# A change to a kernel

A Trainium2 kernel in raw Bass. Each change is traced through the code before it is run; then its result is given, and at the end why.

## The inputs

From the reference program:

~~~python
D_MODEL = 1024
BATCH = 1
SEQ = 512
DEPTH = 1
GRID_W = 64
CTX_LEN = 256
MIX_WIDTH = D_MODEL
FOURIER_HEAD_DIM = 64
FOURIER_WIDTH = MIX_WIDTH // 4
FOURIER_HEADS = FOURIER_WIDTH // FOURIER_HEAD_DIM
SSD_WIDTH = MIX_WIDTH - FOURIER_WIDTH
SSD_HEAD_DIM = 64
SSD_HEADS = SSD_WIDTH // SSD_HEAD_DIM
SSD_GROUPS = 4
SSD_STATE = 128
GROUP_STATE = SSD_GROUPS * SSD_STATE
CONV_WIDTH = 3
CHUNK = 128
D_FF = 2816
N_MOD = 9
MACARON_WEIGHT = 0.5
EPS = 1e-6
CONV_DIM = GROUP_STATE + SSD_WIDTH + GROUP_STATE
PROJ_WIDTH = FOURIER_WIDTH + SSD_WIDTH + CONV_DIM + 2 * SSD_HEADS
DEPTH_2 = 2
HEAD_DIM = 64
BLOCK = 128
ROPE_THETA = 10000.0
FOX_HEADS = 8
DSA_HEADS = 8
IDX_HEADS = 4
IDX_DIM = 64
DSA_TOPK_MAX = 256
RET_HEADS = 8
SWA_Q_HEADS = 8
SWA_KV_HEADS = 2
SWA_WINDOW = 128
N_BRANCH = 4
BRANCH_WIDTH = 8 * HEAD_DIM
N_IN = sum(COL_SIZES)
_drawn_inputs = setup_inputs
def setup_inputs(seed=0):
    out = dict(first_inputs(seed))
    for name, value in second_inputs(seed + 1).items():
        if name != "x":
            out[name + "_2"] = value
    return out
def setup_inputs(seed=0):
    import zlib
    import numpy as np
    out = dict(_drawn_inputs(seed))
    spreads = {}
    factors = {'conv_b': 2.938,
     'd_skip': 3.075,
     'forget_bias_2': 40.416,
     'ret_norm_2': 6.945,
     'attn_sinks_2': 97.107,
     'ffn_norm_2': 3.054,
     'conv_b_2': 5.849,
     'final_norm_2': 21.71}
    for name, (base, spread) in spreads.items():
        noise = np.random.default_rng([zlib.crc32(name.encode()), seed]).standard_normal(out[name].shape)
        drawn = base * np.exp(spread * noise) if base else spread * noise
        out[name] = jnp.asarray(drawn.astype(out[name].dtype))
    for name, factor in factors.items():
        out[name] = (out[name] * factor).astype(out[name].dtype)
    return out
~~~

## The kernel

This version passes the check below. Parts that the changes do not touch are left out, as marked.

~~~python
from contextlib import ExitStack
import numpy as np
import concourse.bass as bass
from concourse import mybir
F32 = mybir.dt.float32
F32R = mybir.dt.float32r
ALU = mybir.AluOpType
ACT = mybir.ActivationFunctionType
AX = mybir.AxisListType
D = 1024
L = 512
LC = 256
FF = 2816
NH = 12
# ... lines 15 to 20 left out
def plan():
    s = []
    def fm(key, pieces):
        s.append((key, tuple(pieces), 0, 8, sum(p[3] for p in pieces)))
# ... lines 25 to 27 left out
    def tm(key, pieces):
        n = sum(p[3] for p in pieces)
        if 8 * n <= CAP:
            s.append((key, tuple(pieces), 0, 8, n))
        else:
            s.append((key, tuple(pieces), 0, 4, n))
            s.append((key, tuple(pieces), 4, 4, n))
    def ffn(n, g_name, g_at, u_name, u_at, d_name, i):
        for g in range(2):
# ... lines 37 to 39 left out
            for m in range(8):
                s.append((n, ((d_name, i, 128 * m, 128),), 11 * g, 6, 128))
                s.append((n, ((d_name, i, 128 * m, 128),), 11 * g + 6, 5, 128))
# ... lines 43 to 52 left out
    for l in range(2):
        w2 = "w_in_2"
        def branch(n):
# ... lines 56 to 58 left out
            for m in range(0, 8, 2):
                if n > 0:
                    cols("gt", w2, l, GT + 1024 * n + 128 * m, 256)
                s.append(("br", (("w_branch_2", (l, n), 128 * m, 256),), 0, 4, 256))
# ... lines 63 to 88 left out
def offsets(stream):
    at, where, out = 0, {}, []
    for _, pieces, k0, nk, nc_ in stream:
# ... lines 92 to 95 left out
        out.append(where[k])
# ... lines 97 to 162 left out
    def do(self, fn, after=(), inc=True):
# ... lines 164 to 172 left out
def flat(x):
# ... lines 174 to 178 left out
    for y in x:
        yield from flat(y)
# ... lines 181 to 191 left out
class Ring:
    def __init__(self, aps):
        self.slots, self.i = [Slot(a) for a in aps], 0
    def take(self):
        for _ in self.slots:
            s = self.slots[self.i % len(self.slots)]
            self.i += 1
            if not s.out:
                s.out = True
                return s
        raise AssertionError("all slots of a ring are held")
def chain(*gens):
    for g in gens:
        yield from g
def program(nc, WS, AW, XT, CT, FW, PR, CN, OUT):
    STREAM = plan()
    OFF, _ = offsets(STREAM)
    ctx = ExitStack()
    names = [0]
    def sbuf(stack, shape, dt=F32):
        names[0] += 1
        return stack.enter_context(nc.sbuf_tensor(f"b{names[0]}", shape, dt))
    with ctx:
        def sem(n):
            return ctx.enter_context(nc.semaphore(n))
        P = Eng(nc.tensor, sem("s_pe"))
        A = Eng(nc.scalar, sem("s_act"))
        V = Eng(nc.vector, sem("s_dve"))
        G = Eng(nc.gpsimd, sem("s_pool"))
        S = Eng(nc.sync, sem("s_sp"))
# ... lines 222 to 226 left out
        def pool(fn, after):
            return G.do(fn, [after, G.now()])
        def dma(eng, out, in_, after=()):
            k = didx[0] % ND
            didx[0] += 1
            eng.wait([after, (dsem[k], dcount[k])] if dcount[k] else after)
            dcount[k] += 16
            eng.e.dma_start(out, in_).then_inc(dsem[k], 16)
            return (dsem[k], dcount[k])
        raw = [sbuf(ctx, [128, CAP]) for _ in range(NR)]
        whi = [sbuf(ctx, [128, CAP], F32R) for _ in range(NS)]
        wlo = [sbuf(ctx, [128, CAP], F32R) for _ in range(NS)]
        X = sbuf(ctx, [128, 8, L])
        HH = sbuf(ctx, [128, 8, L], F32R)
        HL = sbuf(ctx, [128, 8, L], F32R)
        par = sbuf(ctx, [128, NPAR])
        mod = sbuf(ctx, [128, 72, 2])
        gn = sbuf(ctx, [128, 9, 8])
        cc = sbuf(ctx, [128, 8, 2])
        io = sbuf(ctx, [128, 256])
# ... lines 247 to 253 stand in the diff
        PY = Ring(PSt[6:8])
        def pv(name, i=0, n=1):
            return par[:, PAT[name] + i:PAT[name] + i + n]
        st = {"dma": 0, "split": 0, "use": 0}
        raw_tok, raw_free, split_tok, split_free = {}, [[] for _ in range(NR)], {}, [[] for _ in range(NS)]
        def pump_dma(limit):
            while st["dma"] < min(limit, len(STREAM)):
                c = st["dma"]
                _, _, _, nk, n = STREAM[c]
                k = c % NR
                S.wait(raw_free[k])
                S.e.dma_start(raw[k][:, 0:nk * n],
                              WS[OFF[c]:OFF[c] + 128 * nk * n].rearrange("(p f) -> p f", p=128)).then_inc(rsem[k], 16)
                raw_tok[c] = (rsem[k], 16 * (c // NR + 1))
                st["dma"] += 1
        def pump_split(limit):
            while st["split"] < min(limit, len(STREAM)):
                c = st["split"]
                _, _, _, nk, n = STREAM[c]
                r, k, w = c % NR, c % NS, nk * n
# ... lines 274 to 283 left out
        def next_w(key):
# ... lines 285 to 287 left out
            _, _, k0, nk, n = STREAM[c]
# ... lines 289 to 291 left out
            w.tok = split_tok[c]
            w.hi = whi[w.k][:, 0:nk * n].rearrange("p (t n) -> p t n", t=nk)
            w.lo = wlo[w.k][:, 0:nk * n].rearrange("p (t n) -> p t n", t=nk)
            return w
        def done_w(w, tok):
            split_free[w.k] = [tok]
        def barrier():
            t = [e.now() for e in (P, A, V, G) if e.n] + [(dsem[k], dcount[k]) for k in range(ND) if dcount[k]]
            for e in (P, A, V, G):
                e.wait(t)
            return t
        bg = {"gen": None, "rate": 0.0, "due": 0.0}
        def tick(us):
            if pending:
                pending.pop(0)()
            gen = bg["gen"]
            if gen is None:
                return
            bg["due"] += us * bg["rate"]
            while bg["due"] >= 1.0:
                bg["due"] -= 1.0
# ... lines 313 to 319 stand in the diff
        def run(fore, back=(), rate=0.0):
            back = iter(back)
            bg.update(gen=back, rate=rate, due=0.0)
            for _ in fore:
# ... lines 324 to 329 stand in the diff
            t = None
            for k in ks:
                a = after(k)
                for n, (u, v) in enumerate(((0, 0), (0, 1), (1, 0))):
                    begin, end = first and k == ks[0] and n == 0, k == ks[-1] and n == 2
                    t = P.do(lambda e: e.matmul(ps, lhs(k)[u], rhs(k)[v], start=begin, stop=last and end),
                             [a, ps_free if begin else None], inc=end)
                if k != ks[-1]:
                    tick(3 * ps.shape[-1] / 2400.0)
            tick(3 * ps.shape[-1] / 2400.0)
            return t
        def fm_tile(key, nk, src, rdy, N):
            b, k = PS.take(), 0
            while k < nk:
                w = next_w(key)
                t = mm3(b[:, 0:N], b.free, lambda i: (w.hi[:, i - k, :], w.lo[:, i - k, :]), src,
                        list(range(k, k + w.nk)), lambda i: [w.tok, rdy[i]], k == 0, k + w.nk == nk)
                done_w(w, t)
                k += w.nk
            return b, t
        def lin_fm(key, count, src, rdy, N, evac, nk=8):
# ... lines 351 to 354 left out
        def lin_tm(key, count, src, rdy, nb, evac):
            for c in range(count):
                banks, k = [PS.take() for _ in range(nb)], 0
                while k < 8:
# ... lines 359 to 371 left out
        def split(hi, lo, x, after, scale=1.0):
# ... lines 373 to 379 left out
        class Norm:
            def __init__(self, N, n=8):
                self.b, self.N, self.n, self.i, self.held = PY.take(), N, n, 0, None
            def add(self, tile, tok):
                q = T.take()
# ... lines 385 to 397 left out
            def finish(self, scale=1.0 / D):
# ... lines 399 to 401 left out
                a, a2 = rsqrt(s[:, 0:N], self.b[:, 0:N], scale, [self.p, s.free])
                self.b.free = [a]
                return s, a2
        def prenorm(tiles, toks, N, gain, shift, free, out, HH, HL, nr=None):
# ... lines 406 to 411 left out
            for i in range(8):
                q = T.take()
# ... lines 414 to 426 left out
                out.append(o)
# ... lines 428 to 430 left out
        def addnorm(dst, dtoks, tiles, toks, N, gain, nr, out):
            r, t = nr.finish()
            for i in range(8):
                q = T.take()
                v = V.do(lambda e: e.scalar_tensor_tensor(q[:, 0:N], tiles[i], gain(i), r[:, 0:N],
                                                          ALU.mult, ALU.mult), [t, m_tok, toks[i], q.free])
                add = lambda e: e.tensor_tensor(dst[i], dst[i], q[:, 0:N], ALU.add)
                v2 = pool(add, [v, dtoks[i]]) if i % 2 else V.do(add, [v, dtoks[i]])
                q.free = [v2]
                out.append(v2)
                if i == 7:
                    r.free = [v]
                yield
        def src_of(hi, lo, N):
            return lambda k: (hi[:, k, 0:N], lo[:, k, 0:N])
        hsrc = src_of(HH, HL, L)
        d0 = dma(A, par[:, :], PR)
        d1 = dma(A, io[:, :], CN[:, 0:256])
        d2 = dma(A, X[:, :, :], XT.rearrange("p (t n) -> p t n", t=8))
        c_tok = [d1]
        e_tok = V.do(lambda e: e.memset(eps[:, :], 1e-6))
        i_tok = V.do(lambda e: e.tensor_copy(idr[:, :], io[:, 0:12]), [d1])
        m_tok = []
        cat = [A.do(lambda e: e.activation(cc[:, :, 0], pv("c", 0, 8), ACT.Silu), [d0]),
               A.do(lambda e: e.activation(cc[:, :, 1], pv("cctx", 0, 8), ACT.Silu), [d0])]
        mt = [None] * 9
        def ada(ring, blocks):
            pend, todo = [], [(n, kp) for n in blocks for kp in range(4)]
            def load():
                if todo:
                    n, kp = todo.pop(0)
                    s = ring.take()
# ... lines 463 to 468 stand in the diff
                    b = PS.take()
                for k in range(2):
                    p = P.do(lambda e: e.matmul(b[0:2, :], cc[:, 2 * kp + k, :], s[:, 512 * k:512 * k + 512],
                                                start=(kp == 0 and k == 0), stop=(kp == 3 and k == 1)),
                             [tk, cat, b.free], inc=k == 1)
                s.free = [p]
                load()
                if kp == 3:
                    q = T.take()
                    a = A.do(lambda e: e.activation(q[0:2, :], b[0:2, :], ACT.Copy), [p, q.free])
                    b.free = [a]
                    yield
                    b = PS.take()
                    for i in range(4):
                        p = P.do(lambda e: e.transpose(b[:, 2 * i:2 * i + 2], q[0:2, 128 * i:128 * i + 128],
                                                       ident[0:2, 0:2]), [a, b.free, c_tok], inc=i == 3)
                    q.free = [p]
                    bv = b[:, 0:8].rearrange("p (i w) -> p i w", w=2)
                    for w in range(2):
                        v = V.do(lambda e: e.tensor_tensor(mod[:, 4 * n:4 * n + 4, w], bv[:, :, w],
                                                           pv("ada_b", 4 * n, 4), ALU.add), [p, d0])
                    b.free = [v]
                    mt[n // 2] = v
                yield
# ... lines 493 to 505 left out
        def ffn(key, ph, Y, ytok, src, rdy, N, conv=None, norm=None, into=None, yfree=()):
            hh = sbuf(ph, [128, 11, N], F32R)
            hl = sbuf(ph, [128, 11, N], F32R)
            for g in range(2):
                hr = []
                for j in range(11):
                    jj = 11 * g + j
                    bg, tg = fm_tile(key, 8, src, rdy, N)
                    q = T.take()
                    if conv is None:
# ... lines 516 to 518 left out
                        h = T.take()
# ... lines 520 to 522 left out
                    else:
                        def taps(bb, tt, o, f):
                            w0, w1, w2 = (pv("cw2", conv * 132 + 44 * r + f) for r in range(3))
                            a = A.do(lambda e: e.activation(o[:, 0:N], bb[:, 0:N], ACT.Identity,
                                                            bias=pv("cb2", conv * 44 + f), scale=w2), [tt, o.free])
# ... lines 528 to 536 left out
                        h = T.take()
# ... lines 538 to 541 left out
                    hr.append(h.free)
# ... lines 543 to 573 left out
        def conv_silu(out, b, t, ch, N, after):
            w0, w1, w2 = (pv("conv_w", 14 * r + ch) for r in range(3))
            o = T.take()
            a = A.do(lambda e: e.activation(o[:, 0:N], b[:, 0:N], ACT.Identity, bias=pv("conv_b", ch), scale=w1),
                     [t, o.free])
            v = V.do(lambda e: e.scalar_tensor_tensor(o[:, 1:N], b[:, 0:N - 1], w0, o[:, 1:N], ALU.mult, ALU.add), [a])
            v = V.do(lambda e: e.scalar_tensor_tensor(o[:, 0:N - 1], b[:, 1:N], w2, o[:, 0:N - 1], ALU.mult, ALU.add),
                     [v])
            b.free = [v]
            a = A.do(lambda e: e.activation(out, o[:, 0:N], ACT.Silu), [v, after])
            o.free = [a]
            return a
        def turn(dst, src, nb, after):
            b = PS.take()
            for i in range(nb):
                p = P.do(lambda e: e.transpose(b[:, 128 * i:128 * i + 128], src[:, 128 * i:128 * i + 128], ident),
                         [after, b.free if i == 0 else None, c_tok], inc=(i == nb - 1))
            a = A.do(lambda e: e.activation(dst, b[:, 0:128 * nb].rearrange("p (i n) -> p i n", i=nb), ACT.Copy), [p])
            b.free = [a]
            return a, p
        def upto(strip, j, lo, n, ofs=0):
            at = 385 + lo - 128 * j + ofs
# ... lines 596 to 628 stand in the diff
                       (8, 4, 1, "mpre", None)):
                v = gains(*a_)
            m_tok = [v]
            barrier()
        toks, rdy = [], []
        with ExitStack() as ph:
            yc, ytc = yx[:, 0:4, :].rearrange("p a (b n) -> p (a b) n", b=2), [None] * 8
            hold = {}
            def side():
                yield from addnorm(x, [d2] * 8, tiles_of(yx), ytx, L, gain(1), nx, toks)
                yield from prenorm(x, toks, L, gain(2), shift(3, 0), [P.now()], rdy, HH, HL)
                hold["n"] = Norm(LC)
            class Late:
                def add(self, tile, tok):
                    hold["n"].add(tile, tok)
            run(ffn("ffn1c", ph, yc, ytc, src_of(HC, LW, LC), rdyc, LC, norm=Late(), yfree=toks),
                side(), 0.3)
            assert len(toks) == 8
            toks_c = []
            barrier()
        mx = ExitStack()
        h0 = sbuf(mx, [128, 2, 4, 192])
        nalog = sbuf(mx, [128, 24])
        dt = sbuf(mx, [128, 4, 24])
        da = sbuf(mx, [128, 4, 24])
        acol = sbuf(mx, [128, 4, 24])
        nacol = sbuf(mx, [128, 4, 24])
        lnd = sbuf(mx, [128, 4, 24])
        arow = sbuf(mx, [12, 2, L])
        masks = sbuf(mx, [128, 256])
        sz, uf = yx[:, 0:6, :], yx[:, 6:8, :].rearrange("p a (b n) -> p (a b) n", b=2)
        dd = sbuf(mx, [128, 256])
        fw = sbuf(mx, [128, 2, 128])
        a = A.do(lambda e: e.activation(nalog[:, :], pv("alog", 0, 24), ACT.Exp), [d0])
        na_tok = V.do(lambda e: e.tensor_scalar(nalog[:, :], nalog[:, :], -1.0, None, ALU.mult), [a])
        cT = sbuf(mx, [128, 4, L])
        bT = sbuf(mx, [128, 4, L])
# ... lines 666 to 678 stand in the diff
        mf, mb = masks[:, 0:128], masks[:, 128:256]
        zt = [None] * 6
        with ExitStack() as ph:
            strips = sbuf(ph, [128, 1800])
            cdt = sbuf(ph, [128, 2, 24])
            cda = sbuf(ph, [128, 2, 24])
            wg = sbuf(ph, [128, 2, 24])
            tmp = sbuf(ph, [128, 4, 4, 24])
            xw = sbuf(ph, [128, 2, 2, 192])
            strips_t = dma(A, strips[:, :], CN[:, CAT["sf"]:CAT["sf"] + 1800])
            ds = [strips_t]
            sf, sb_ = strips[:, 0:900], strips[:, 900:1800]
            ddd = [dma(A, dd[:, :], CN[:, CAT["dc"]:CAT["dc"] + 256])]
            z = V.do(lambda e: e.memset(fw[:, :, :], 0.0))
            dfw = [dma(A, fw[64 * (h % 2):64 * (h % 2) + 64, h // 2, 64 * (h % 2):64 * (h % 2) + 64], FW[h], [z])
                   for h in range(4)]
            def ev_dt(dst, out):
                def ev(c, tb, b, t):
                    v = V.do(lambda e: e.tensor_tensor(dst[:, tb, :], b[:, 0:24], pv("dtb", 0, 24), ALU.add), [t])
                    b.free = [v]
                    out.append(v)
                return ev
            def sums():
# ... lines 702 to 708 left out
                for i in range(4):
                    for d, (strip, js) in enumerate(((sf, range(0, i + 1)), (sb_, range(i, 4)))):
# ... lines 711 to 718 left out
                                                            lnd[:, i, 12 * d:12 * d + 12], ALU.subtract), [p, ln])
                        v2 = V.do(lambda e: e.tensor_scalar(nacol[:, i, 12 * d:12 * d + 12],
                                                            acol[:, i, 12 * d:12 * d + 12], -1.0, None, ALU.mult), [v1])
                        b.free = [v1, v2]
                    yield
                sums_tok["col"] = [v1, v2]
                for d, strip in enumerate((sf, sb_)):
                    b = PS.take()
                    for j in range(4):
                        p = P.do(lambda e: e.matmul(b[0:12, :], da[:, j, 12 * d:12 * d + 12],
                                                    upto(strip, j, 0, 512), start=(j == 0), stop=(j == 3)),
                                 [ds, b.free if j == 0 else None])
                    r = V.do(lambda e: e.tensor_copy(arow[:, d, :], b[0:12, :]), [p])
                    b.free = [r]
                    rows.append(r)
                    yield
            dts, sums_tok, rdyc, rows = [], {}, [], []
            run(lin_tm("dt", 1, hsrc, rdy, 4, ev_dt(dt, dts)))
            szf = yx[:, :, :].rearrange("p a b -> p (a b)")
            xt = szf[:, 0:1536].rearrange("p (a b) -> p a b", a=2)
# ... lines 739 to 750 stand in the diff
                    v = V.do(lambda e: e.tensor_tensor(cda[:, i, :], cdt[:, i, :], nalog[:, :], ALU.mult), [v])
                yield
                for i in range(2):
                    for d, (strip, js, o) in enumerate(((sb_, range(i, 2), 1), (sf, range(0, i + 1), -1))):
                        js = list(js)
                        b = PS.take()
                        for j in js:
                            p = P.do(lambda e: e.matmul(b[:, 0:12], upto(strip, j, 128 * i, 128, o),
                                                        cda[:, j, 12 * d:12 * d + 12],
                                                        start=(j == js[0]), stop=(j == js[-1])),
                                     [v, b.free if j == js[0] else None])
                        a = A.do(lambda e: e.activation(wg[:, i, 12 * d:12 * d + 12], b[:, 0:12], ACT.Exp), [p])
                        b.free = [a]
                        yield
                sums_tok["w"] = V.do(lambda e: e.tensor_tensor(wg[:, :, :], wg[:, :, :], cdt[:, :, :], ALU.mult), [a])
            def side():
                yield from addnorm(cx, [dcx] * 8, tiles_of(yc), ytc, LC, gain(7), hold["n"], toks_c)
                yield from prenorm(cx, toks_c, LC, gain(8), shift(3, 1), [P.now()], rdyc, HC, LW)
                yield from sums()
            run(lin_fm("xbc", 14, hsrc, rdy, L, ev_x), side(), 0.5)
            run(lin_tm("cdt", 1, src_of(HC, LW, LC), rdyc, 2, ev_dt(cdt, cdts)))
            run(lin_fm("cxb", 10, src_of(HC, LW, LC), rdyc, LC, ev_c), csums(), 0.5)
            pfree = [None, None]
            for g in range(4):
                for d in range(2):
                    for i in range(2):
                        for r in range(3):
                            h = 3 * g + r
                            v = V.do(lambda e: e.tensor_scalar(
                                xw[:, d, i, 64 * r:64 * r + 64], xt[:, i, 64 * h:64 * h + 64],
                                wg[:, i, 12 * d + h:12 * d + h + 1], None, ALU.mult), [sums_tok["w"], tt, pfree[d]])
                    b = PS.take()
                    for i in range(2):
                        p = P.do(lambda e: e.matmul(b[:, 0:192], bt[:, i, 128 * g:128 * g + 128], xw[:, d, i, :],
                                                    start=(i == 0), stop=(i == 1)), [v, tt, b.free if i == 0 else None])
# ... lines 786 to 788 left out
            barrier()
        arh, arl = (t[0:12, :, :].rearrange("p (d a) n -> p d (a n)", d=2)[:, :, 0:L] for t in (HC, LW))
        for d in range(2):
            sums_tok["row", d] = split(arh[:, d, :], arl[:, d, :], arow[:, d, :], rows)
        gg = CX[:, :, :].rearrange("p (a b) n -> p a (b n)", b=2)
        ar = sbuf(mx, [128, 2, 2, L])
        tabs = Ring([sbuf(mx, [128, 512]) for _ in range(3)])
        ut, rdy8 = [], [None] * 8
        def fourier():
            todo, held = [(m, cs, i) for m in range(2) for cs in range(2) for i in range(4)], []
            def load():
                if todo:
                    _, cs, i = todo.pop(0)
                    s, at = tabs.take(), CAT[("cl", "sl")[cs]] + 512 * i
                    held.append((s, dma(S, s[:, :], CN[:, at:at + 512], s.free)))
            for _ in range(3):
                load()
            for m in range(2):
                pc, pt = [T.take(), T.take()], []
                for cs in range(2):
                    b = PS.take()
                    for i in range(4):
                        s, tk = held.pop(0)
# ... lines 812 to 820 left out
                    pt.append(a)
# ... lines 822 to 837 left out
                tick(0.86)
                yield
        def ev_uf(c, tb, b, t):
            a = A.do(lambda e: e.activation(uf[:, tb, :], b[:, 0:256], ACT.Copy), [t])
            b.free = [a]
            ut.append(a)
        def ev_z(m, b, t):
            a = A.do(lambda e: e.activation(sz[:, m, :], b[:, :], ACT.Tanh, scale=0.5), [t])
            zt[m] = V.do(lambda e: e.scalar_tensor_tensor(sz[:, m, :], sz[:, m, :], 1.0, b[:, :], ALU.add, ALU.mult), [a])
            b.free = [zt[m]]
        act_ = sums_tok["col"]
        state, arfree, gt_, ztoks, ybs = {}, [[None, None], [None, None]], {}, [None] * 6, {}
        gfree = [None]
        def group(g):
            gt_[g] = []
            for i in range(4):
                b = PS.take()
                p = P.do(lambda e: e.matmul(b[:, :], bT[:, g, 128 * i:128 * i + 128], cT[:, g, :],
                                            start=True, stop=True), [btt[g], ct[g], b.free])
                a = A.do(lambda e: e.activation(gg[:, i, :], b[:, :], ACT.Copy), [p, gfree[0]])
# ... lines 858 to 868 stand in the diff
                    p = P.do(lambda e: e.matmul(b[:, :], idr[0:12, h:h + 1].to_broadcast([12, 128]), part[:, d, :],
                                                start=(n == 0), stop=(n == 1)),
                             [sums_tok["row", d], i_tok, b.free if n == 0 else None], inc=n == 1)
                a = A.do(lambda e: e.activation(ar[:, hp, d, :], b[:, :], ACT.Copy), [p, arfree[hp]])
                b.free = [a]
                art.append(a)
# ... lines 875 to 884 stand in the diff
            q, dg = TB.take(), TB.take()
            art = state["art", h]
            V.do(lambda e: e.scalar_tensor_tensor(dg[:, 0:128], ar[:, hp, 0, lo:hi], acol[:, i, hf:hf + 1], mf,
                                                  ALU.subtract, ALU.add), [art, act_, dm, dg.free])
            v = V.do(lambda e: e.scalar_tensor_tensor(dg[:, 128:256], ar[:, hp, 1, lo:hi], acol[:, i, hb:hb + 1], mb,
                                                      ALU.subtract, ALU.add))
            al = None
            if i > 0:
                al = A.do(lambda e: e.activation(q[:, 0:lo], ar[:, hp, 1, 0:lo], ACT.Exp, bias=nacol[:, i, hb:hb + 1]),
                          [art, act_, q.free])
            if i < 3:
                al = A.do(lambda e: e.activation(q[:, hi:512], ar[:, hp, 0, hi:512], ACT.Exp,
                                                 bias=nacol[:, i, hf:hf + 1]), [art, act_, q.free])
            a = A.do(lambda e: e.activation(dg[:, 256:512], dg[:, 0:256], ACT.Exp), [v])
            arfree[hp] = [a, v]
            state[h, i] = (q, dg, al, a)
        def u2(h, i):
            lo, hi = 128 * i, 128 * i + 128
            q, dg, al, a = state[h, i]
            m_, w = T.take(), None
            if i > 0:
# ... lines 906 to 917 left out
            state[h, i] = (m_, [v, w])
        def u3(h, i):
            hp = h % 2
            yb = ybs[h // 2]
            m_, v = state.pop((h, i))
            p = P.do(lambda e: e.matmul(yb[64 * hp:64 * hp + 64, :], xtx[:, i, 64 * h:64 * h + 64], m_[:, :],
                                        start=False, stop=(i == 3)), [v, xtt[h // 2]])
            m_.free = [p]
            if hp == 1 and i == 3:
                t = h // 2
                assert zt[t] is not None
                ztoks[t] = V.do(lambda e: e.scalar_tensor_tensor(sz[:, t, :], sz[:, t, :], 0.5, yb[:, :],
                                                                 ALU.mult, ALU.mult), [p, zt[t]])
                yb.free = [ztoks[t]]
        units = [(h, i) for h in range(NH) for i in range(4)]
        def group_norm(hf_):
            assert hdone
            sq = []
            for i in range(3):
# ... lines 937 to 939 left out
                sq.append((q, a))
            done = []
            for o, seq in enumerate([[(0, 0, 128, 0, 128, True, False), (1, 0, 64, 0, 128, False, True)],
                                     [(0, 0, 128, 0, 64, True, False), (1, 0, 64, 0, 64, False, True),
                                      (2, 0, 128, 64, 128, True, False), (1, 64, 128, 64, 128, False, True)],
                                     [(1, 64, 128, 0, 128, True, False), (2, 0, 128, 0, 128, False, True)]]):
                b = PS.take()
                for t_, k0, k1, r0, r1, s0, s1 in seq:
                    p = P.do(lambda e: e.matmul(b[r0:r1, :], ones[k0:k1, 0:r1 - r0], sq[t_][0][k0:k1, :],
                                                start=s0, stop=s1), [[s[1] for s in sq], b.free])
                done.append(p)
                q2 = T.take()
                a, v = rsqrt(q2[:, :], b[:, :], 1.0 / 192, [p, q2.free])
                b.free = [a]
                ti = 3 * hf_ + o
                v = V.do(lambda e: e.scalar_tensor_tensor(q2[:, :], sz[:, ti, :], pv("ssdn", ti), q2[:, :],
                                                          ALU.mult, ALU.mult), [v])
                rdy8[2 + ti] = split(HH[:, 2 + ti, :], HL[:, 2 + ti, :], q2[:, :], [v, hdone])
                q2.free = rdy8[2 + ti]
                yield
            for s in sq:
                s[0].free = done
        def ssd():
# ... lines 963 to 968 stand in the diff
                    yield
                if 0 <= k - 2:
                    u3(*units[k - 2])
                    yield
                if 0 <= k - 1 < len(units):
                    u2(*units[k - 1])
                    yield
                    if k >= 2 and units[k - 2] == (8, 3):
                        for _ in group_norm(0):
                            pass
                    h, i = units[k - 1]
# ... lines 980 to 987 stand in the diff
            yield
        hdone = []
        run(chain(lin_fm("z", 6, hsrc, rdy, L, ev_z), lin_tm("uf", 1, hsrc, rdy, 4, ev_uf), mark(), fourier()),
            ssd(), 2.0)
        run(group_norm(1))
        rdy = rdy8
        barrier()
        mx.close()
        ystk.close()
        cstk.close()
        with ExitStack() as ph:
            Y, yt = sbuf(ph, [128, 8, L]), [None] * 8
            nr = Norm(L)
            def ev_o(m, b, t):
                yt[m] = A.do(lambda e: e.activation(Y[:, m, :], b[:, :], ACT.Copy), [t])
                b.free = [yt[m]]
                nr.add(Y[:, m, :], yt[m])
            run(lin_fm("wo", 8, hsrc, rdy, L, ev_o))
            nt, rdy = [], []
            run(addnorm(x, toks, tiles_of(Y), yt, L, gain(3), nr, nt))
            barrier()
        toks = nt
        run(prenorm(x, toks, L, gain(4), shift(6, 0), [P.now()], rdy, HH, HL))
        with ExitStack() as ph:
# ... lines 1012 to 1016 left out
            barrier()
        toks = nt
        run(prenorm(x, toks, L, parg("an", 0), None, [P.now()], rdy, HH, HL))
        for l in range(2):
            with ExitStack() as ph:
# ... lines 1022 to 1038 left out
                dc = [dma(A, cs[:, :], CN[:, CAT["cos"]:CAT["cos"] + 1024]),
                      dma(A, cmb[:, :], CN[:, CAT["cm"]:CAT["cm"] + 768]),
                      dma(A, blk[:, :], CN[:, CAT["blk"]:CAT["blk"] + 128])]
                def rope(dst, toks_, free=None):
                    def ev(m, b, t):
                        flush()
                        q, at = T.take(), [None]
                        a = A.do(lambda e: e.activation(q[:, :], b[:, :], ACT.Copy), [t, q.free])
                        g = pool(lambda e: e.tensor_tensor(q[:, :], q[:, :], cos, ALU.mult), [a, dc])
                        def part(k):
                            o, i = 32 * k, 32 * (k ^ 1)
                            at[0] = V.do(lambda e: e.tensor_tensor(dst[o:o + 32, m, :], b[i:i + 32, :],
# ... lines 1051 to 1053 left out
                        def last():
                            toks_[m] = V.do(lambda e: e.tensor_tensor(dst[:, m, :], dst[:, m, :], q[:, :], ALU.add),
# ... lines 1056 to 1058 left out
                        pending.extend([lambda k=k: part(k) for k in range(4)] + [last])
                    return ev
                def keep(dst, toks_):
                    def ev(m, b, t):
                        toks_[m] = A.do(lambda e: e.activation(dst[:, m, :], b[:, :], ACT.Copy), [t])
                        b.free = [toks_[m]]
                    return ev
                def keep_tm(dst, toks_, w, free=None):
                    def ev(c, tb, b, t):
                        a = A.do(lambda e: e.activation(dst[:, tb, 256 * c:256 * c + w], b[:, 0:w], ACT.Copy),
                                 [t, free])
                        b.free = [a]
                        toks_.append(a)
                    return ev
                def heads(qT, kT, vt, q_tok, k_tok, v_tok, kof, vof, mask, spans, yt, yfree, extra=None, sink=None):
                    units = [(t, j, p_) for t in range(4) for j in range(4) for p_ in range(2)]
                    state, banks = {}, {}
                    def s1(u):
                        t, j, p_ = units[u]
# ... lines 1078 to 1085 left out
                        if extra is not None:
                            for k, row in enumerate((nFh, nFl)):
# ... lines 1088 to 1105 left out
                        state[u] = (Lg, a, n, lo)
                    def s2(u):
                        Lg, a, n, lo = state[u]
# ... lines 1109 to 1120 left out
                        Pt = T.take()
                        a = A.do(lambda e: e.activation(Pt[:, 0:n], b[:, 0:n], ACT.Copy), [p, Pt.free])
                        b.free = [a]
                        state[u] = (Pt, a, n, lo)
                    def s3(u):
                        t, j, p_ = units[u]
                        h = 2 * t + p_
                        Pt, a, n, lo = state.pop(u)
                        if j == 0 and p_ == 0:
                            banks[t] = PY.take()
                        yb = banks[t]
                        nb = n // 128
                        for i in range(nb):
                            p = P.do(lambda e: e.matmul(
                                yb[64 * p_:64 * p_ + 64, 128 * j:128 * j + 128],
                                vt[:, lo // 128 + i, vof(h):vof(h) + 64], Pt[:, 128 * i:128 * i + 128],
                                start=(i == 0), stop=(i == nb - 1)),
                                [a, v_tok, yb.free if j == 0 else None], inc=(i == nb - 1))
                        Pt.free = [p]
                        if j == 3 and p_ == 1:
                            yt[t] = A.do(lambda e: e.activation(yf[:, t, :], yb[:, :], ACT.Copy), [p, yfree])
                            yb.free = [yt[t]]
                    for k in range(len(units) + 5):
# ... lines 1144 to 1146 left out
                        if 0 <= k - 3 < len(units):
                            s2(k - 3)
                            yield
                        if k < len(units):
                            s1(k)
                            yield
                def select(j):
                    n = 128 * (j + 1)
                    sc = T.take()
# ... lines 1156 to 1187 left out
                def retention(yt, yfree, D0, D1):
                    units = [(h, i) for h in range(8) for i in range(4)]
                    state, banks, dhs = {}, {}, {}
                    ring = Ring([D0, D1])
                    def c1(u):
                        h, i = units[u]
                        if i == 0:
                            s = ring.take()
                            dhs[h] = (s, dma(S, s[:, :], CN[:, CAT["dh"] + 512 * h:CAT["dh"] + 512 * h + 512],
# ... lines 1197 to 1210 left out
                        state[u] = (q, v, n)
                    def c2(u):
                        h, i = units[u]
                        q, v, n = state.pop(u)
                        if i == 0 and h % 2 == 0:
                            banks[h // 2] = PY.take()
                        yb = banks[h // 2]
                        p = P.do(lambda e: e.matmul(yb[64 * (h % 2):64 * (h % 2) + 64, 128 * i:512],
                                                    V1[:, i, 64 * h:64 * h + 64], q[:, 0:n],
                                                    start=(i == 0), stop=(i == 3)), [v, vtt, yb.free])
                        q.free = [p]
                        state["p"] = p
                    def norm(t):
                        yb, p = banks[t], state["p"]
                        r, d = T.take(), T.take()
                        a = A.do(lambda e: e.activation(r[:, :], yb[:, :], ACT.Copy), [p, r.free])
                        yb.free = [a]
# ... lines 1228 to 1242 left out
                    for k in range(len(units) + 3):
# ... lines 1244 to 1246 left out
                        if k < len(units):
                            c1(k)
                            yield
                        if k >= 3 and (k - 3) % 8 == 7:
                            yield from norm((k - 3) // 8)
# ... lines 1252 to 1260 left out
                def branch(first, yr):
                    for m in range(0, 8, 2):
                        qs = []
                        if not first:
                            for j in range(2):
                                b2, t2 = gate(m + j)
                                q = T.take()
                                a = A.do(lambda e: e.activation(q[:, :], b2[:, :], ACT.Tanh, scale=0.5), [t2, q.free])
                                b2.free = [a]
                                qs.append((q, a))
                        w = next_w("br")
                        for j in range(2):
# ... lines 1273 to 1284 left out
                            else:
                                q, a = qs[j]
# ... lines 1287 to 1302 left out
                dst_ = dma(A, strip, CN[:, CAT["sf"]:CAT["sf"] + 900])
# ... lines 1304 to 1307 left out
                def forget():
# ... lines 1309 to 1321 left out
                    nft.append(split(nFh, nFl, nF, [v]))
# ... lines 1323 to 1378 left out
                barrier()
            toks, rdy = nt, []
            run(prenorm(x, toks, L, parg("fn", 8 * l), None, [P.now()], rdy, HH, HL, nr))
            with ExitStack() as ph:
# ... lines 1383 to 1388 left out
                barrier()
# ... lines 1390 to 1394 left out
        for i in range(8):
            q = T.take()
            v = V.do(lambda e: e.scalar_tensor_tensor(q[:, :], X[:, i, :], pv("fin", i), r[:, :],
                                                      ALU.mult, ALU.mult), [t, toks[i], q.free])
            tk = dma(S, OUT[:, 512 * i:512 * i + 512], q[:, :], [v])
            q.free = [tk]
            ot.append(tk)
        S.wait(ot)
        assert st["use"] == len(STREAM)
def kernel(**inputs):
    import numpy as _np
    import concourse.bacc as _bacc
    from concourse import mybir as _mybir
    from concourse.bass_utils import run_bass_kernel_spmd as _run
    g = {k: _np.asarray(v) for k, v in inputs.items()}
    def cols(v, n):
        return v.reshape(n, 128).T
# ... lines 1412 to 1418 left out
    for (_, pieces, k0, nk, n), at in zip(stream, off):
# ... lines 1420 to 1422 left out
        dst = ws[at:at + 128 * nk * n].reshape(128, nk, n)
        c = 0
        for name, i, c0, w in pieces:
            src = g[name][i][128 * k0:128 * (k0 + nk), c0:c0 + w]
            dst[:, :, c:c + w] = src.reshape(nk, 128, w).transpose(1, 0, 2)
# ... lines 1428 to 1440 left out
    pr = _np.concatenate([par[k] for k, _ in PAR], axis=1)
# ... lines 1442 to 1445 left out
    arrays = {"in_w": ws, "in_ada": aw, "in_x": fm(g["x"]), "in_ctx": fm(g["ctx"]), "in_fw": _np.ascontiguousarray(g["fourier_w"][0]),
# ... lines 1447 to 1454 left out
~~~

## The check

Each version is built for the chip and then run in the instruction-level simulator with its race detector on. The run must end, and the outputs must be finite and agree with the reference within bounds. A version can fail by a data race, a semaphore race, a deadlock, NaN or inf, wrong values, a read of memory that it has not written, or a refusal by the build. The simulator fills memory that was never written with NaN and refuses most reads of bytes that still belong to an earlier tile.

## Change 1, to the kernel above

~~~diff
--- before.py
+++ after.py
@@ -247,7 +247,7 @@
         idr = sbuf(ctx, [128, 12], F32R)
         ident, ones = io[:, 0:128], io[:, 128:256]
         eps, dummy = sbuf(ctx, [128, 1]), sbuf(ctx, [128, 1])
-        T = Ring([sbuf(ctx, [128, 512]) for _ in range(5)])
+        T = Ring([sbuf(ctx, [128, 512]) for _ in range(6)])
         TB = Ring([sbuf(ctx, [128, 512]) for _ in range(5)])
         PSt = [ctx.enter_context(nc.psum_tensor(f"ps{i}", [128, 512], F32)) for i in range(8)]
         PS = Ring(PSt[0:6])
@@ -313,7 +313,10 @@
                 bg["gen"] = None
                 next(gen, None)
                 bg["gen"] = gen
-        pending = []
+        pending, late = [], []
+        def settle():
+            while late:
+                late.pop(0)()
         def flush():
             while pending:
                 pending.pop(0)()
@@ -324,6 +327,7 @@
                 pass
             bg["gen"] = None
             flush()
+            settle()
             for _ in back:
                 pass
         def mm3(ps, ps_free, lhs, rhs, ks, after, first=True, last=True):
@@ -463,6 +467,7 @@
                     pend.append((n, kp, s, dma(S, s[:, :], AW[4 * n + kp], s.free)))
             for _ in range(len(ring.slots)):
                 load()
+            yield
             while pend:
                 n, kp, s, tk = pend.pop(0)
                 if kp == 0:
@@ -596,33 +601,38 @@
             return strip[:, at:at + n]
         pump_dma(NR)
         x = tiles_of(X)
+        cstk = ExitStack()
+        CX = sbuf(cstk, [128, 8, LC])
+        HC = sbuf(cstk, [128, 8, LC], F32R)
+        LW = sbuf(cstk, [128, 8, LC], F32R)
         with ExitStack() as ph:
             ring = Ring([sbuf(ph, [128, 1024]) for _ in range(12)])
             strand = ada(ring, range(4))
             next(strand)
+            next(strand)
             nr = Norm(L)
             for i in range(8):
                 nr.add(x[i], d2)
+            dcx = dma(A, CX[:, :, :], CT.rearrange("p (t n) -> p t n", t=8))
             run(strand)
             m_tok = [gains(0, 1, 0, "n1pre", None), gains(6, 1, 1, "n1pre", None)]
-            barrier()
+            edge = barrier()
         rdy = []
         run(prenorm(x, [d2] * 8, L, gain(0), shift(0, 0), [], rdy, HH, HL, nr))
-        cstk = ExitStack()
-        CX = sbuf(cstk, [128, 8, LC])
-        HC = sbuf(cstk, [128, 8, LC], F32R)
-        LW = sbuf(cstk, [128, 8, LC], F32R)
-        dcx = dma(A, CX[:, :, :], CT.rearrange("p (t n) -> p t n", t=8))
         cx = tiles_of(CX)
         rdyc = []
         ystk = ExitStack()
         yx, ytx = sbuf(ystk, [128, 8, L]), [None] * 8
         with ExitStack() as ph:
             ring = Ring([sbuf(ph, [128, 1024]) for _ in range(2)])
+            for s in ring.slots:
+                s.free = edge
             nx = Norm(L)
+            strand = ada(ring, range(4, 18))
+            next(strand)
             def side():
                 yield from prenorm(cx, [dcx] * 8, LC, gain(6), shift(0, 1), [], rdyc, HC, LW)
-                yield from ada(ring, range(4, 18))
+                yield from strand
             run(ffn("ffn1", ph, yx, ytx, hsrc, rdy, L, norm=nx), side(), 0.3)
             for a_ in ((1, 2, 0, "n1post", 0.5), (2, 4, 0, "mpre", None), (3, 5, 0, "mpost", 1.0),
                        (4, 7, 0, "n2pre", None), (5, 8, 0, "n2post", 0.5), (7, 2, 1, "n1post", 0.5),
@@ -666,13 +676,16 @@
         xtx = sbuf(mx, [128, 4, 768])
         ct, xtt, btt = [None] * 4, [None] * 6, [None] * 4
         def ev_x(m, b, t):
+            settle()
             if m < 4:
                 ct[m] = conv_silu(cT[:, m, :], b, t, m, L, None)
             elif m < 10:
                 o = T.take()
                 a = conv_silu(o[:, :], b, t, m, L, o.free)
-                xtt[m - 4], p = turn(xtx[:, :, 128 * (m - 4):128 * (m - 4) + 128], o, 4, a)
-                o.free = [p]
+                def to_tokens():
+                    xtt[m - 4], p = turn(xtx[:, :, 128 * (m - 4):128 * (m - 4) + 128], o, 4, a)
+                    o.free = [p]
+                late.append(to_tokens)
             else:
                 btt[m - 10] = conv_silu(bT[:, m - 10, :], b, t, m, L, None)
         dm = dma(A, masks[:, :], CN[:, CAT["mf"]:CAT["mf"] + 256])
@@ -739,12 +752,15 @@
             bt = szf[:, 1536:2560].rearrange("p (a b) -> p a b", a=2)
             tt, cdts = [], []
             def ev_c(m, b, t):
+                settle()
                 o = T.take()
                 a = conv_silu(o[:, 0:LC], b, t, 4 + m, LC, o.free)
                 dst = xt[:, :, 128 * m:128 * m + 128] if m < 6 else bt[:, :, 128 * (m - 6):128 * (m - 6) + 128]
-                a2, p = turn(dst, o, 2, [a, toks_c])
-                o.free = [p]
-                tt.append(a2)
+                def to_tokens():
+                    a2, p = turn(dst, o, 2, [a, toks_c])
+                    o.free = [p]
+                    tt.append(a2)
+                late.append(to_tokens)
             def csums():
                 v = softplus(cdt[:, :, :], [tmp[:, i, 0:2, :] for i in range(4)], cdts)
                 for i in range(2):
@@ -858,11 +874,8 @@
                 b.free = [a]
                 gt_[g].append(a)
         def head(h):
-            g, r, hp = h // 3, h % 3, h % 2
-            if hp == 0:
-                ybs[h // 2] = PY.take()
-            yb = ybs[h // 2]
-            art = []
+            g, hp = h // 3, h % 2
+            art, qs = [], []
             for d in range(2):
                 b = PS.take()
                 for n, part in enumerate((arh, arl)):
@@ -875,10 +888,17 @@
                 q = T.take()
                 a = A.do(lambda e: e.activation(q[:, :], ar[:, hp, d, :], ACT.Exp), [a, q.free])
                 v = pool(lambda e: e.tensor_tensor(q[:, :], q[:, :], cT[:, g, :], ALU.mult), [a, ct[g]])
+                qs.append((q, v))
+            state["art", h], state["q", h] = art, qs
+        def head_in(h):
+            g, r, hp = h // 3, h % 3, h % 2
+            if hp == 0:
+                ybs[h // 2] = PY.take()
+            yb = ybs[h // 2]
+            for d, (q, v) in enumerate(state.pop(("q", h))):
                 p = P.do(lambda e: e.matmul(yb[64 * hp:64 * hp + 64, :], h0[:, d, g, 64 * r:64 * r + 64], q[:, :],
                                             start=(d == 0), stop=False), [v, h0t, yb.free if d == 0 else None])
                 q.free = [p]
-            state["art", h] = art
         def u1(h, i):
             hp, hf, hb = h % 2, h, 12 + h
             lo, hi = 128 * i, 128 * i + 128
@@ -963,6 +983,8 @@
             group(0)
             head(0)
             yield
+            head_in(0)
+            yield
             for k in range(len(units) + 2):
                 if k < len(units):
                     u1(*units[k])
@@ -980,8 +1002,8 @@
                     if i == 3 and h % 3 == 2 and h < NH - 1:
                         group(h // 3 + 1)
                         yield
-                if k < len(units) and units[k][1] == 1 and units[k][0] + 1 < NH:
-                    head(units[k][0] + 1)
+                if k < len(units) and units[k][1] in (0, 2) and units[k][0] + 1 < NH:
+                    (head if units[k][1] == 0 else head_in)(units[k][0] + 1)
                     yield
         def mark():
             hdone.append(P.now())
~~~

### Trace

1. The hunks, in order.
   - `T` grows from 5 to 6 slots of [128, 512] fp32, 2048 bytes more per partition.
   - `late` and `settle()` are added, and `run` calls `settle()` after `flush()`.
   - `ada` gains a `yield` after its first loads.
   - `CX`, `HC`, `LW` are allocated before the 12-slot ring. `dcx` is issued earlier, `edge = barrier()` is kept, the two new ring slots get `s.free = edge`, and the second strand is started before `run`.
   - `ev_x` and `ev_c` defer `turn` (PE transpose, one PS bank, one held T slot).
   - `head` is split. `head` now fills `ar` and two T slots; `head_in` takes the PY bank and does the two matmuls.
   - The schedule calls `head` at i = 0 and `head_in` at i = 2, where `head` ran at i = 1.

2. Layout of the first phase. Let B be the offset after the fixed buffers. `CX`, `HC`, `LW` are 8 KiB each and take B to B+24 KiB. The ring's 12 slots of 4 KiB take B+24 to B+72. After `ph` closes, `yx` takes B+24 to B+40, the 2-slot ring B+40 to B+48, and `hh`, `hl` (22 KiB each) B+48 to B+92. The old first phase peaked at B+48 and the later one at B+92, so the earlier allocation sets no new peak in these two phases. Only the 2 KiB of `T` is added there. The full total needs omitted lines.

3. Does a DMA on S overwrite an old ring slot? The new slots at B+40 to B+48 are old slots 4 and 5, and `barrier()` makes only P, A, V, G wait. The new `s.free = edge` reaches `dma(S, s[:, :], AW[...], s.free)`, so S waits on the barrier's P, A, V and `dsem` tokens. That covers both the matmul reads and the old DMA writes. `yx`, `hh` and `hl` are compute-written by engines that passed the barrier. Closed by `s.free = edge`.

4. Could the early `dcx` hang or race? `CX` no longer overlaps the ring, and no printed line touches it earlier. `dma` makes A wait for the previous use of `dsem[k]`. That DMA is earlier in the program, and a refill waits only for a P token whose inputs `cat` were issued on A before. No cycle forms. Each `dsem[k]` is reused only after its full count, as the DMA page of the Trainium skill requires for completion. `prenorm(cx, [dcx] * 8, ...)` waits for it.

5. The extra `yield` in `ada`. In the first phase, the first `next` loads 12 slots and the second processes (n=0, kp=0), as the single `next` did. In the second phase, `next(strand)` loads two slots and `yield from strand` resumes. Each trip does `s.free = [p]` before `load()`, so `ring.take()` finds a slot. The shared list `edge` is replaced, not changed. No load is lost.

6. Deferred transposes in `ev_x`. At m = 4, `o` is held and the closure stored. At m = 5, `settle()` transposes m = 4 and frees its `o` before the next take. At m = 10, `settle()` does m = 9. `m`, `o`, `a` are locals of each call, so late binding does not mix them. `xtt[m - 4]` is an item assignment. Every `xtt` exists before `u3`.

7. The same in `ev_c`, m = 0 to 9. The last closure runs in the new `settle()` of `run`, before the rest of `back`, so all ten tokens are in `tt` before the `xw` loop. `csums` does not read `tt`. `turn` still waits for `[a, toks_c]` before its A write over the `yc` area. In PS, `b` is held while `turn` takes another: two banks, plus nothing held by the printed `sums` or `csums` across a yield. One more T slot is held between evacuations, and `T` has one more slot. Inside the callback, `settle()` has already freed the old one.

8. `ar` reuse after moving `head` earlier. At k = (h, 0), `head(h+1)` writes `ar[:, (h+1) % 2]`, last read by `u1(h-1, 3)` one trip before. That call left `arfree[hp] = [a, v]`. The `al` reads precede `a` on A, and the first V read precedes `v`; the PSUM page of the Trainium skill calls both queues strict FIFO. The art tokens are stored before the first `u1(h+1, 0)`. Printed accesses are ordered.

9. The PY banks. `head_in(h+1)` with h odd, at k = (h, 2), takes the second PY slot while pair h // 2 holds the other. `u3(h, 3)` frees that one later. `u3(h+1, 0)` runs at k = (h+1, 2), after `head_in(h+1)` at (h, 2), so `ybs` is set. The start matmul precedes the `start=False` ones on the same in-order PE. For hp = 1 it writes partitions 64 to 127. The Trainium skill's PSUM page gives `first_mm` a zero region of bank × written quadrants, so the open group on 0 to 63 keeps its bits. First trip: `head(0)`, yield, `head_in(0)`, then `u1(0, 0)`. Last: at h = 11 the test `units[k][0] + 1 < NH` stops it. Each `("q", h)` is popped once.

10. Does `T` run out, reaching `raise AssertionError("all slots of a ring are held")`? The two `q` slots are now held from (h, 0) to (h, 2). `u2` holds one `m_` until the next trip's `u3`. Fourier holds two in `pc`. That is 5 of 6, with one left for a transient.

11. The tightest point is `group_norm(0)`, run when `units[k - 2] == (8, 3)`, so k = 37 = (9, 1). Then `head(10)` of k = 36 holds two, `m_` of (9, 0) holds one, and `q2` takes one: 4. The three `sq` slots come from lines left out. If they come from `T`, the count is 7 against 6 and the build stops; the old count would have been 5 of 5. If they come from `TB`, unit 37's `q, dg` plus three make 5 of 5 there, and `T` stays at 4 plus anything fourier still holds. Both readings fit the old sizes. The deciding line is left out, so this stays open and is the main risk.

12. The GpSimd product: `qs.append((q, v))` keeps the pool token, and `head_in` waits `[v, h0t, ...]` before reading `q`. `pool` uses SBUF operands only and waits `G.now()`, so the Q7 ordering rule is kept. `q.free = [p]` comes after the matmul.

13. Weighing. All printed orderings close. The riskiest new access is the S DMA into the two-slot ring, closed by `s.free = edge`. The main open matter is T occupancy at k = 37, which would surface as a build assertion; no printed line establishes it, and the enlargement to 6 fits the visible steady count. The forecast is a pass, with that reservation.

Verdict before the run: it passes the check (chance of passing: 68 in 100).

### Result

The version passed the check.

## Why change 1 passed

A near version failed with a data race:

~~~text
RaceCondition: Single-core race (core 0)
READ(b39) without proper synchronization with prior op WRITE(b48) that updates s_d8 to 32, but this READ only waited on s_d8 >= 0. The prior op is SDMA packets on HWDGE queue of SP (qSPDynamicHW) engines 0,1,2,3,4,5,6,7,8,9,10,11,12,13,14,15 (#19 on engine 0).
Prior Instruction I-315 :  SP DMACopy wait:S[s_d8]>=16 out=[dt.float32@b48_set:[[1024, 128], [1, 1024]]] in=[dt.float32@in_ada_set+2097152:[[1024, 128], [1, 1024]]] queue=qSPDynamicHW mode=Copy oob_is_err=True cce_op=AluOpType.bypass single_packet=False ant_dge_precooked=True  update:S[s_d8]+=16
[cut]
~~~

From that version to this one:

~~~diff
--- before.py
+++ after.py
@@ -617,5 +617,5 @@
             run(strand)
             m_tok = [gains(0, 1, 0, "n1pre", None), gains(6, 1, 1, "n1pre", None)]
-            barrier()
+            edge = barrier()
         rdy = []
         run(prenorm(x, [d2] * 8, L, gain(0), shift(0, 0), [], rdy, HH, HL, nr))
@@ -626,4 +626,6 @@
         with ExitStack() as ph:
             ring = Ring([sbuf(ph, [128, 1024]) for _ in range(2)])
+            for s in ring.slots:
+                s.free = edge
             nx = Norm(L)
             strand = ada(ring, range(4, 18))
~~~

The break could most easily have come at the second `ada` strand. `next(strand)` now issues its two loads at once on S, into a ring laid over the old one. `barrier()` makes only P, A, V and G wait. The line that holds S is `s.free = edge`, which `dma(S, s[:, :], AW[4 * n + kp], s.free)` waits on.

The near version lacks `edge = barrier()` and that loop. Its I-315 reads `in_ada_set+2097152`; 2097152 / 131072 = 16 = 4 * 4 + 0, the first load of `range(4, 18)`. So b48 is new slot 0. Counting back over `yx` and twelve slots makes b39 likely old slot 4, and both start 40 KiB past the same base. I-315 waited only for s_d8 >= 16, an earlier DMA's completion, so it could overwrite b39 before its likely reader, a PE matmul of the first strand.

The rule comes from message and code: a DMA write into reused bytes must be ordered, here by a wait on the issuing queue, after their earlier readers on other engines. Before the change the new ring also lay over old slots with empty `free` lists. Its loads were issued later, inside `side()`, likely behind weight loads held by `S.wait(raw_free[k])`; the calls that pump them are left out.

On a chip. No chip run of this version is shown, and a pass in the simulator leaves that open.

The trace in hindsight. The forecast was right. Step 3 decided it: slots at 40 to 48 KiB are old slots 4 and 5, and `s.free = edge` makes S wait.

Step 4: "a refill waits only for a P token" is false; `dma` also waits for `(dsem[k], dcount[k])`. Its no-cycle finding stands, since that count belongs to an earlier DMA.

Step 11 rested on left-out lines. Its count holds: k = 37 is (9, 1), and two `q`, one `m_`, one `q2` and three `sq` would need 7 of 6 `T` slots. The build succeeded, so the reading with all three `sq` from `T` is ruled out. The open space total and `T` occupancy are settled for the build too.

To carry over. When a prefetch DMA is issued earlier into a buffer laid over a closed scope's memory, check that the issuing queue itself waits for the old readers. A barrier that leaves that queue out, or a wait for the reused semaphore of another DMA that was issued before those readers had finished, does not by itself do it.
